# A change to a kernel

A Trainium2 kernel in Tile. Each change is traced through the code before it is run; then its result is given, and at the end why.

## The inputs

From the reference program:

~~~python
D_MODEL = 1024
BATCH = 1
SEQ = 512
DEPTH = 2
MIX_WIDTH = D_MODEL // 2
N_BRANCH = 3
NORM_EPS = 1e-6
SGU_GROUPS = 4
SGU_CHUNK = 128
SGU_WIDTH = MIX_WIDTH
SGU_GROUP_DIM = SGU_WIDTH // SGU_GROUPS
SWA_HEADS = 8
SWA_KV_HEADS = 2
SWA_HEAD_DIM = MIX_WIDTH // SWA_HEADS
SWA_GROUP = SWA_HEADS // SWA_KV_HEADS
WINDOW = 128
ROPE_THETA = 500000.0
ROPE_DIM = SWA_HEAD_DIM // 4
DN_HEADS = 4
DN_HEAD_DIM = MIX_WIDTH // DN_HEADS
DN_CONV = 4
DN_CHUNK = 64
D_FF = ((8 * D_MODEL // 3 + 255) // 256) * 256
IN_WIDTHS = (SGU_WIDTH, SGU_WIDTH,
             SWA_HEADS * SWA_HEAD_DIM, SWA_KV_HEADS * SWA_HEAD_DIM, SWA_KV_HEADS * SWA_HEAD_DIM,
             3 * MIX_WIDTH, MIX_WIDTH, DN_HEADS, DN_HEADS,
             N_BRANCH * D_MODEL)
IN_COLS = sum(IN_WIDTHS)
kernel_name = 'hybrid_gated_parallel_mixers'
_first_inputs = setup_inputs
~~~

The reference program's inputs, by name, type and shape:

~~~text
x: float32 [1, 512, 1024]
positions: int32 [1, 512]
attn_norm: float32 [2, 1024]
w_in: float32 [2, 1024, 6920]
sgu_ln_g: float32 [2, 512]
sgu_ln_b: float32 [2, 512]
sgu_w: float32 [2, 4, 128, 128]
sgu_b: float32 [2, 4, 128]
attn_sinks: float32 [2, 8]
dn_conv_w: float32 [2, 4, 1536]
dn_a_log: float32 [2, 4]
dn_dt_bias: float32 [2, 4]
dn_norm: float32 [2, 128]
w_branch: float32 [2, 3, 512, 1024]
w_out: float32 [2, 1024, 1024]
ffn_norm: float32 [2, 1024]
w_gate_up: float32 [2, 1024, 5632]
w_down: float32 [2, 2816, 1024]
final_norm: float32 [1024]
~~~

## The kernel

This version passes the check below. Parts that the changes do not touch are left out, as marked.

~~~python
import math
from contextlib import ExitStack
import numpy as np
import concourse.bass as bass
import concourse.tile as tile
from concourse import mybir
from concourse._compat import with_exitstack
F32 = mybir.dt.float32
F32R = mybir.dt.float32r
I32 = mybir.dt.int32
AF = mybir.ActivationFunctionType
ALU = mybir.AluOpType
PE = mybir.EngineType.PE
AX = mybir.AxisListType
P = 128
T = 512
NCH = T // P
D = 1024
KT = D // P
DEPTH = 2
FF = 2816
KF = FF // P
EPS = 1e-6
HEAD_PERM = [0, 4, 1, 5, 2, 6, 3, 7]
# ... lines 25 to 32 stand in the diff
    return math.ldexp(round(m * (1 << bits)), e - bits)
@with_exitstack
def hybrid_kernel(ctx, tc, x0, pos, wi, wkv, wb, wo, wg, wd, gn, convw, lng, lnb, sguw, sgub,
                  sinks, alog, dtb, dnn, out, depth=DEPTH, dbg=None):
    nc = tc.nc
    PSUM = bass.MemoryType.PSUM
    dbg = dbg or {}
    const = ctx.enter_context(tc.tile_pool(name="const", bufs=1))
    lay = ctx.enter_context(tc.tile_pool(name="lay", bufs=1))
    base = ctx.enter_context(tc.tile_pool(name="base", bufs=1))
    wst = ctx.enter_context(tc.tile_pool(name="wst", bufs=3))
    psum = ctx.enter_context(tc.tile_pool(name="psum", bufs=4, space=PSUM))
    dram = ctx.enter_context(tc.tile_pool(name="dram", bufs=1, space=bass.MemoryType.DRAM))
    uid = [0]
    def nm(s):
        uid[0] += 1
        return f"{s}_{uid[0]}"
    pools = {}
    def pg(tag, name, shape=(P, T), dt=F32):
        return pools["mix"].tile(list(shape), dt, tag=tag, name=nm(name), bufs=PAGES[tag])
    def rot(name):
        return base.tile([P, T], F32, tag="rot", name=nm(name), bufs=N_ROT)
# ... lines 55 to 61 stand in the diff
    nc.gpsimd.memset(ones, 1.0)
    def tri(name, pattern, base_, cm, cmp):
        t = cst([P, P], name)
        nc.gpsimd.affine_select(t, ones, pattern=pattern, compare_op=cmp, fill=0.0, base=base_,
                                channel_multiplier=cm)
        return t
    ident = tri("ident", [[1, P]], 0, -1, ALU.is_equal)
# ... lines 69 to 76 stand in the diff
        nc.gpsimd.affine_select(v, v, pattern=[[b, P // b], [0, b]],
                                compare_op=ALU.is_ge, fill=0.0, base=b - 1, channel_multiplier=-1)
        blk[b] = t
    lm = {}
    for b in LEVELS:
        t = cst([P, P], f"lm{b}")
        nc.gpsimd.tensor_tensor(t, blk[2 * b], blk[b], ALU.subtract)
# ... lines 84 to 95 stand in the diff
    nc.vector.memset(nhalf, -0.5)
    cosT = cst([P, NCH, 8], "cosT")
    sinT = cst([P, NCH, 8], "sinT")
    def rope_tables():
        with tc.tile_pool(name="rope", bufs=1) as rp:
# ... lines 101 to 132 left out
    def wload(src, n=1024):
# ... lines 134 to 152 left out
    def tm_group(srcs, width, xs):
        banks = [mm_bank() for _ in range(NCH)]
        for j, src in enumerate(srcs):
            wh, wl = wload(src, 2 * width)
            for c in range(NCH):
                tk = slice(c * P, (c + 1) * P)
                for kk in range(2):
                    xh, xl = xs[2 * j + kk]
                    sl = slice(kk * width, (kk + 1) * width)
                    o = banks[c][:, :width]
                    nc.tensor.matmul(o, lhsT=xh[:, tk], rhs=wh[:, sl], start=j == 0 and kk == 0, stop=False)
                    nc.tensor.matmul(o, lhsT=xh[:, tk], rhs=wl[:, sl], start=False, stop=False)
                    nc.tensor.matmul(o, lhsT=xl[:, tk], rhs=wh[:, sl], start=False, stop=j == 3 and kk == 1)
        return banks
# ... lines 167 to 171 left out
    class Norm:
        def __init__(self, gi, final=False):
            self.gi = gi
            self.final = final
            self.acc = rot("sqacc")
            self.xs = []
        def add(self, k, xt):
            g = gnt[:, self.gi, k:k + 1]
            if not self.final:
                xh, xl = split_hl(k)
                nc.scalar.activation(xh, xt, AF.Copy, scale=g)
                nc.vector.scalar_tensor_tensor(xl, xt, g, xh.bitcast(F32), ALU.mult, ALU.subtract)
                self.xs.append((xh, xl))
            if k == 0:
                nc.scalar.activation(self.acc, xt, AF.Square)
            else:
                sq = rot("sq")
                nc.scalar.activation(sq, xt, AF.Square)
                nc.gpsimd.tensor_tensor(self.acc, self.acc, sq, ALU.add)
        def finish(self):
            ps = bank("pa")
            for c in range(NCH):
                nc.tensor.matmul(ps[:, c:c + 1], lhsT=self.acc[:, c * P:(c + 1) * P], rhs=ones[:, 0:1],
                                 start=True, stop=True)
            ms = base.tile([P, NCH], F32, tag="ms", name=nm("ms"), bufs=2)
            nc.vector.tensor_scalar(ms, ps[:, :NCH], 1.0 / D, EPS, ALU.mult, ALU.add)
            self.rst = base.tile([P, NCH], F32, tag="rst", name=nm("rst"), bufs=2)
            nc.gpsimd.tensor_tensor(self.rst, ms, nhalf[:, :NCH], ALU.pow)
            dg = rot("dg")
            nc.vector.tensor_tensor(dg.rearrange("p (c t) -> p c t", c=NCH),
                                    ident.unsqueeze(1).broadcast_to([P, NCH, P]),
                                    self.rst.unsqueeze(2).broadcast_to([P, NCH, P]), ALU.mult)
            pr = bank("pa")
            nc.tensor.matmul(pr, lhsT=ones, rhs=dg, start=True, stop=True)
            self.rep = base.tile([P, T], F32, tag="rep", name=nm("rep"))
            nc.vector.tensor_copy(self.rep, pr)
    xscr = dram.tile([KT, P, T], F32, name="xscr")
    def dump(name, ap):
        if name in dbg:
            nc.sync.dma_start(dbg[name], ap)
    def layer(l, norm):
        xs = norm.xs
        rst, rep = norm.rst, norm.rep
        mix = tc.tile_pool(name=f"mix{l}", bufs=1, reuse_waits="tile")
        pools["mix"] = mix.__enter__()
        def lp(shape, name, src, pool=lay):
            t = pool.tile(shape, F32, tag=name, name=nm(name))
            nc.sync.dma_start(t, src)
            return t
        cw = lp([P, 12, 4], "cw", convw[l])
        snk = lp([P, 8], "snk", sinks[l])
# ... lines 223 to 231 stand in the diff
        nc.vector.tensor_scalar(rst8, rst, 0.125, None, ALU.mult)
        rsth = lay.tile([P, NCH], F32, tag="rsth", name=nm("rsth"))
        nc.vector.tensor_scalar(rsth, rst, 0.5, None, ALU.mult)
        def br_tiles():
            return ([pg("ax", "brH", dt=F32R) for i in range(4)], [pg("ax", "brL", dt=F32R) for i in range(4)])
        kraw = pg("kv", "kraw", [P, NCH, P])
        ba = lay.tile([P, NCH, 8], F32, tag="ba", name=nm("ba"))
        banks = tm_group([wkv[l, j] for j in range(4)], 264, xs)
        vt = pg("kv", "vt", [P, NCH, P])
        for c in range(NCH):
            r = rst[:, c:c + 1]
            nc.scalar.activation(kraw[:, c, :], banks[c][:, 0:128], AF.Copy, scale=r)
            nc.scalar.activation(vt[:, c, :], banks[c][:, 128:256], AF.Copy, scale=r)
            nc.vector.tensor_scalar(ba[:, c, :], banks[c][:, 256:264], r, None, ALU.mult)
        def small(name, n=16, bufs=1):
            return lay.tile([P, n], F32, tag=name, name=nm(name), bufs=bufs)
        def v44(t):
            return t.rearrange("p (c h) -> p c h", h=4)
        bet = small("bet")
        nc.vector.tensor_scalar(v44(bet), ba[:, :, 0:4], -1.0, 80.0, ALU.mult, ALU.min)
        nc.scalar.activation(bet, bet, AF.Exp)
# ... lines 253 to 275 left out
        gg = small("gg")
# ... lines 277 to 282 left out
        egc, ekd, ecd = ex[:, 0:16], ex[:, 16:32], ex[:, 32:48]
        negc = small("negc")
# ... lines 285 to 288 left out
        zg = [pg("zg", "zg", [P, T]) for c in range(NCH)]
        def dn_proj(gi):
            qk, vv = [], []
            for hl in range(2):
                h = 2 * gi + hl
                t2 = [pg("fm", "dk", [P, T]), pg("fm", "dq", [P, T])]
                tv = pg("fm", "dv", [P, T])
                for which, dst in ((1, t2[0]), (0, t2[1]), (2, tv)):
                    ti = which * 4 + h
                    ps = fm_tile(wi[l, CI_QKV + ti], xs)
                    pre = rot("pre")
                    nc.vector.tensor_tensor(pre, ps, rep, ALU.mult)
                    cv = rot("cv")
                    nc.vector.tensor_scalar(cv, pre, cw[:, ti, 3:4], None, ALU.mult)
                    for i in (2, 1, 0):
                        n = 3 - i
                        nc.vector.scalar_tensor_tensor(cv[:, n:], pre[:, :T - n], cw[:, ti, i:i + 1], cv[:, n:],
                                                       ALU.mult, ALU.add)
                    nc.scalar.activation(pre, cv, AF.Tanh, scale=0.5)
                    nc.vector.scalar_tensor_tensor(dst, pre, 1.0, cv, ALU.add, ALU.mult)
# ... lines 309 to 363 stand in the diff
                        nc.tensor.matmul(o[:, a, :], lhsT=qk[hl][0][:, tk], rhs=qk[hl][a][:, tk],
# ... lines 365 to 409 stand in the diff
                    py = bank("pd")
                    for hl in range(2):
                        nc.tensor.matmul(py[:, hl * P:(hl + 1) * P], lhsT=bm[:, hl, :], rhs=Tm[:, hl, :],
# ... lines 413 to 425 stand in the diff
                        for hl in range(2):
                            nc.tensor.matmul(pz[:, hl * P:(hl + 1) * P], lhsT=ys[:, hl, :], rhs=U[:, hl, :],
                                             start=True, stop=True)
                            nc.tensor.matmul(pz[0:64, 256 + hl * 64:256 + (hl + 1) * 64], lhsT=U[0:64, hl, 0:64],
                                             rhs=ys[0:64, hl, 0:64], start=True, stop=True)
# ... lines 431 to 490 stand in the diff
                                     start=True, stop=True)
                if c > 0:
                    nc.vector.tensor_tensor(o_, h2(pa), o_, ALU.add)
# ... lines 494 to 509 stand in the diff
            nc.vector.scalar_tensor_tensor(w, w, 1.0 / 0.044715, x, ALU.add, ALU.mult)
# ... lines 511 to 520 stand in the diff
                gv = pg("gv", "gv", [P, T])
                nc.scalar.activation(gv, banks[c], AF.Copy, scale=rst[:, c:c + 1])
                gelu2(gv)
                vns.append(gv)
            us = []
            for m in range(4):
                ps = fm_tile(wi[l, CI_U + m], xs)
                u = pg("ax", "u", [P, T])
# ... lines 529 to 538 stand in the diff
                nc.vector.bn_stats(st6, gv)
                mv = lay.tile([P, 2], F32, tag="mv", name=nm("mv"), bufs=2)
                nc.vector.bn_aggr(mv, st6)
                rs = lay.tile([P, 1], F32, tag="rs", name=nm("rs"), bufs=2)
                nc.vector.tensor_scalar(rs, mv[:, 1:2], 4 * EPS, None, ALU.add)
                nc.gpsimd.tensor_tensor(rs, rs, nhalf[:, 0:1], ALU.pow)
                nc.vector.tensor_scalar(gv, gv, mv[:, 0:1], rs, ALU.subtract, ALU.mult)
                nc.gpsimd.tensor_tensor(gv, gv, lg_, ALU.mult)
                nc.gpsimd.tensor_tensor(gv, gv, lb_, ALU.add)
# ... lines 548 to 554 left out
                tk = slice(c * P, (c + 1) * P)
# ... lines 556 to 558 left out
        def sgu_branch(mxs, aH, aL):
            for c in range(NCH):
                tk = slice(c * P, (c + 1) * P)
# ... lines 562 to 565 left out
        def q_proj():
            banks = tm_group([wi[l, CI_Q + j] for j in range(4)], 512, xs)
            qks = []
            for c in range(NCH):
                qk = pg("aq", "aq", [P, 8, 64])
                nc.scalar.activation(qk.rearrange("p h d -> p (h d)"), banks[c], AF.Copy,
                                     scale=rst8[:, c:c + 1])
                qks.append(qk)
            return qks
        def attention(qks):
# ... lines 576 to 588 left out
            for c in range(NCH):
# ... lines 590 to 606 left out
                for j in range(4):
# ... lines 608 to 624 left out
                    for a in range(2):
                        nc.scalar.activation(pr[:, a, :w], pr[:, a, :w], AF.Exp, bias=ng[:, a:a + 1],
                                             accum_out=rsum[:, a:a + 1])
# ... lines 628 to 638 left out
                with tc.manual_schedule(engines={PE}):
                    for j in range(4):
                        for a in range(2):
                            i = 2 * j + a
                            for bb in range(nb):
                                nc.tensor.matmul(po[:, i * 64:(i + 1) * 64], lhsT=PT[j][:, a * nb + bb, :],
                                                 rhs=vt[:, c0 + bb, a * 64:(a + 1) * 64],
                                                 start=bb == 0, stop=bb == nb - 1)
                ob = qk
                nc.vector.tensor_tensor(ob, po.rearrange("p (h d) -> p h d", h=8),
                                        den.unsqueeze(2).broadcast_to([P, 8, 64]), ALU.mult)
                obs.append(ob.rearrange("p h d -> p (h d)"))
            return obs
        def to_branch(srcs, bH, bL, c):
            tk = slice(c * P, (c + 1) * P)
            pt = bank("pa")
            for i, s in enumerate(srcs):
                nc.tensor.transpose(pt[:, i * P:(i + 1) * P], s, ident)
            for i in range(len(srcs)):
                nc.scalar.copy(bH[i][:, tk], pt[:, i * P:(i + 1) * P])
                nc.vector.tensor_tensor(bL[i][:, tk], pt[:, i * P:(i + 1) * P], bH[i][:, tk].bitcast(F32),
                                        ALU.subtract)
        merged = [None] * KT
        gts = {}
        def gate(bi, m, tag):
            pgt = fm_tile(wi[l, CI_G + bi * KT + m], xs)
            gt = pg(tag, "gt")
            with tc.high_priority():
# ... lines 667 to 669 left out
        def branch(bi, bH, bL, first):
            bx = list(zip(bH, bL))
            w = None
            for m in range(KT):
# ... lines 674 to 679 left out
                gt = gts[bi, m]
                with tc.high_priority():
# ... lines 682 to 684 left out
                    else:
                        nc.gpsimd.tensor_tensor(merged[m], merged[m], gt, ALU.add)
        def z_proj():
            banks = tm_group([wi[l, CI_Z + j] for j in range(4)], 512, xs)
            for c in range(NCH):
                z = zg[c]
                nc.scalar.activation(z, banks[c], AF.Tanh, scale=rsth[:, c:c + 1])
                nc.vector.scalar_tensor_tensor(z, z, 1.0, banks[c], ALU.add, ALU.mult)
                zv = z.rearrange("p (h e) -> p h e", h=4)
                nc.vector.scalar_tensor_tensor(zv, zv, rsth[:, c:c + 1], dn.unsqueeze(1).broadcast_to([P, 4, P]),
# ... lines 695 to 710 stand in the diff
                mxs = sgu(vns, us, ln)
            for m in range(KT):
                gate(0, m, "fm")
            for m in range(PAGES["gt"]):
                gate(1, m, "gt")
            H, L = box["A"] = br_tiles()
            with tc.high_priority(offset=PRIO):
                sgu_branch(mxs, H, L)
            branch(0, H, L, True)
            H, L = box["B"] = br_tiles()
            with tc.high_priority(offset=PRIO):
                for c in range(NCH):
                    to_branch([obs[c][:, i * P:(i + 1) * P] for i in range(4)], H, L, c)
            branch(1, H, L, False)
            for m in range(PAGES["gt"]):
                gate(2, m, "gt")
            H, L = box["C"] = br_tiles()
            with tc.high_priority(offset=PRIO):
                for gi in range(2):
                    for c in range(NCH):
                        to_branch([zg[c][:, (2 * gi + i) * P:(2 * gi + i + 1) * P] for i in range(2)],
                                  H[2 * gi:2 * gi + 2], L[2 * gi:2 * gi + 2], c)
            branch(2, H, L, False)
            for key in "ABC":
                for i in range(4):
# ... lines 736 to 742 stand in the diff
            ms_.append((mh, ml_))
        nx = Norm(2 * l + 1)
        xold = x0 if l == 0 else xscr
        for m in range(KT):
            ps = fm_tile(wo[l, m], ms_)
            xt = rot("xt")
            nc.sync.dma_start(xt, xold[m])
            nc.vector.tensor_tensor(xt, ps, xt, ALU.add)
            nc.sync.dma_start(xscr[m], xt)
            nx.add(m, xt)
        nx.finish()
        mix.__exit__(None, None, None)
        last = l == depth - 1
        with tc.tile_pool(name=f"ffn{l}", bufs=1, reuse_waits="tile") as fp:
            hx, rep2 = nx.xs, nx.rep
            act = []
            for i in range(KF):
                pgt = fm_tile(wg[l, 2 * i], hx)
                pup = fm_tile(wg[l, 2 * i + 1], hx)
                s = rot("s")
                nc.vector.tensor_tensor(s, pgt, rep2, ALU.mult)
                nc.scalar.activation(s, s, AF.Silu)
                nc.gpsimd.tensor_tensor(s, s, rep2, ALU.mult)
                nc.vector.tensor_tensor(s, pup, s, ALU.mult)
                ah = fp.tile([P, T], F32R, tag=f"aH{i}", name=nm("aH"))
                al_ = fp.tile([P, T], F32R, tag=f"aL{i}", name=nm("aL"))
                nc.scalar.copy(ah, s)
                nc.gpsimd.tensor_tensor(al_, s, ah.bitcast(F32), ALU.subtract)
                act.append((ah, al_))
            nn = Norm(2 * DEPTH if last else 2 * l + 2, final=last)
            xf = []
            for m in range(KT):
                pd = mm_bank()
                for j, (k0, k1) in enumerate(((0, 8), (8, 16), (16, 22))):
                    w = wload(wd[l, m, :, k0 * P:k1 * P], (k1 - k0) * P)
                    fm_acc(pd, w, 0, act[k0:k1], j == 0, j == 2)
                if last:
                    xt = fp.tile([P, T], F32, tag=f"xf{m}", name=nm("xf"))
                else:
                    xt = rot("xt")
                nc.sync.dma_start(xt, xscr[m])
                nc.vector.tensor_tensor(xt, pd, xt, ALU.add)
                if not last:
                    nc.sync.dma_start(xscr[m], xt)
                nn.add(m, xt)
                xf.append(xt)
            nn.finish()
            if last:
                for m in range(KT):
                    nc.vector.scalar_tensor_tensor(xf[m], xf[m], gnt[:, nn.gi, m:m + 1], nn.rep,
                                                   ALU.mult, ALU.mult)
                    nc.sync.dma_start(out[m], xf[m])
        return nn
    norm = Norm(0)
    for k in range(KT):
        xt = rot("xt")
        nc.sync.dma_start(xt, x0[k])
        norm.add(k, xt)
    norm.finish()
    rope_tables()
    for l in range(depth):
        norm = layer(l, norm)
def _tiles_fm(w):
    K, C = w.shape
    return w.reshape(K // P, P, C // P, P).transpose(2, 1, 0, 3).reshape(C // P, P, K)
def _tiles_tm(w):
    K, C = w.shape
    return w.reshape(K // (2 * P), 2, P, C).transpose(0, 2, 1, 3).reshape(K // (2 * P), P, 2 * C)
def _rep(a):
    return np.ascontiguousarray(np.broadcast_to(a[..., None, :], a.shape[:-1] + (P,) + a.shape[-1:]))
def _layout(x, positions, attn_norm, w_in, sgu_ln_g, sgu_ln_b, sgu_w, sgu_b, attn_sinks, dn_conv_w, dn_a_log,
            dn_dt_bias, dn_norm, w_branch, w_out, ffn_norm, w_gate_up, w_down, final_norm):
    L = w_in.shape[0]
    cuts = np.cumsum([0, 512, 512, 512, 128, 128, 1536, 512, 4, 4, 3072])
    perm = np.concatenate([np.arange(h * 64, (h + 1) * 64) for h in HEAD_PERM])
    wi, wkv, wb, wg, wd, wo = [], [], [], [], [], []
    for l in range(L):
        u, v, q, k, vb, qkv, z, be, a, gt = [w_in[l][:, cuts[i]:cuts[i + 1]] for i in range(10)]
        wi.append(np.concatenate([_tiles_fm(qkv), _tiles_fm(u), _tiles_tm(q[:, perm]), _tiles_tm(v), _tiles_tm(z),
                                  _tiles_fm(gt)]))
        wkv.append(_tiles_tm(np.concatenate([k, vb, be, a], axis=1)))
# ... lines 824 to 849 left out
def kernel(**inputs):
    import concourse.bacc as bacc
    from concourse.bass_utils import run_bass_kernel_spmd
    lay = _layout(**{k: np.asarray(v) for k, v in inputs.items()})
    nc = bacc.Bacc("TRN2", target_bir_lowering=False, num_devices=1)
    arrays, args = {}, []
    for name in _ORDER:
        a = np.ascontiguousarray(lay[name])
        arrays[f"in_{name}"] = a
        args.append(nc.dram_tensor(f"in_{name}", a.shape, mybir.dt.from_np(a.dtype), kind="ExternalInput").ap())
# ... lines 860 to 865 left out
~~~

## The check

Each version is built for the chip and then run in the instruction-level simulator with its race detector on. The run must end, and the outputs must be finite and agree with the reference within bounds. A version can fail by a data race, a semaphore race, a deadlock, NaN or inf, wrong values, a read of memory that it has not written, or a refusal by the build. The simulator fills memory that was never written with NaN and refuses most reads of bytes that still belong to an earlier tile. Tile gives a tile its slot at its first write; tiles of one tag take their slots in the order in which the code first writes them, while other ready work may be reordered; a deadlock over slots is found when the kernel is built.

## Change 1, to the kernel above

~~~diff
--- before.py
+++ after.py
@@ -25,8 +25,9 @@
 LEVELS = [16, 32]
 CI_QKV, CI_U, CI_Q, CI_V, CI_Z, CI_G = 0, 12, 16, 20, 24, 28
 N_CI = 52
-PAGES = {"kv": 2, "aq": 4, "fm": 12, "zg": 4, "gv": 4, "ax": 8, "lk": 8, "gt": 4}
-N_ROT = 6
+PAGES = {"kv": 2, "aq": 4, "fm": 12, "zg": 4, "gv": 4, "ax": 8, "la": 8, "kd": 4, "gt": 4}
+BANKS = {"pa": 1, "pd": 3}
+N_ROT = 5
 PRIO = 6000
 def f32_bits(v, bits):
     m, e = math.frexp(v)
@@ -55,7 +56,7 @@
     def mm_bank():
         return psum.tile([P, 512], F32, tag="mm", name=nm("mm"))
     def bank(tag):
-        return psum.tile([P, 512], F32, tag=tag, name=nm(tag), bufs=2)
+        return psum.tile([P, 512], F32, tag=tag, name=nm(tag), bufs=BANKS[tag])
     def cst(shape, name, dt=F32):
         return const.tile(shape, dt, name=name, tag=name)
     ones = cst([P, P], "ones")
@@ -69,8 +70,10 @@
     tri_le = tri("tri_le", [[1, P]], 0, -1, ALU.is_ge)
     tri_gt = tri("tri_gt", [[-1, P]], 0, 1, ALU.is_gt)
     blk = {}
+    tmp = tc.tile_pool(name="tmpc", bufs=1, reuse_waits="tile")
+    tmpc = tmp.__enter__()
     for b in (16, 32, 64):
-        t = cst([P, P], f"blk{b}")
+        t = cst([P, P], f"blk{b}") if b == 16 else tmpc.tile([P, P], F32, name=f"blk{b}")
         v = t.rearrange("p (n b) -> p n b", b=b)
         nc.gpsimd.affine_select(v, ones.rearrange("p (n b) -> p n b", b=b), pattern=[[-b, P // b], [0, b]],
                                 compare_op=ALU.is_ge, fill=0.0, base=0, channel_multiplier=1)
@@ -84,12 +87,13 @@
         nc.gpsimd.tensor_tensor(t, t, tri_le, ALU.mult)
         lm[b] = t
     amask = cst([P, 2, P], "amask")
-    zer = cst([P, P], "zer")
+    zer = tmpc.tile([P, P], F32, name="zer")
     nc.gpsimd.memset(zer, 0.0)
     nc.gpsimd.affine_select(amask[:, 0, :], zer, pattern=[[1, P]], compare_op=ALU.is_gt, fill=-1e30, base=0,
                             channel_multiplier=-1)
     nc.gpsimd.affine_select(amask[:, 1, :], zer, pattern=[[-1, P]], compare_op=ALU.is_ge, fill=-1e30, base=0,
                             channel_multiplier=1)
+    tmp.__exit__(None, None, None)
     half = cst([P, 16], "half")
     nc.vector.memset(half, 0.5)
     nhalf = cst([P, 16], "nhalf")
@@ -223,9 +227,6 @@
         al = lp([P, 4], "al", alog[l])
         db = lp([P, 4], "db", dtb[l])
         dn = lp([P, P], "dn", dnn[l])
-        wsT = lp([P, 4, P], "wsT", sguw[l])
-        bsr = lp([P, 4, P], "bsr", sgub[l])
-        nc.gpsimd.tensor_tensor(wsT, wsT, tri_le.unsqueeze(1).broadcast_to([P, 4, P]), ALU.mult)
         nsnk = lay.tile([P, 8], F32, tag="nsnk", name=nm("nsnk"))
         nc.vector.tensor_scalar(nsnk, snk, -1.0, None, ALU.mult)
         rst8 = lay.tile([P, NCH], F32, tag="rst8", name=nm("rst8"))
@@ -309,55 +310,61 @@
                 qk.append(t2)
                 vv.append(tv)
             return qk, vv
-        def dn_group(gi, qk, vv, wk):
-            hs = [2 * gi, 2 * gi + 1]
-            def wt(shape, name, bufs=1):
-                return wk.tile(shape, F32, tag=name, name=nm(name), bufs=bufs)
-            def h2(t):
-                return t[:, :256].rearrange("p (h i) -> p h i", h=2)
-            def bc(m):
-                return m.unsqueeze(1).broadcast_to([P, 2, P])
-            def colb(t, i):
-                return t[:, i:i + 2].unsqueeze(2).broadcast_to([P, 2, P])
-            blkscr = dram.tile([8, 16 * 1032], F32, name=nm("blkscr"), tag=f"blkscr{gi}")
-            las, kns, fqs = [], [], []
-            for c in range(NCH):
+        class Delta:
+            def __init__(self, gi, qk, vv, wk):
+                self.gi, self.qk, self.vv, self.wk = gi, qk, vv, wk
+                self.blkscr = dram.tile([8, 16 * 1032], F32, name=nm("blkscr"), tag=f"blkscr{gi}")
+                self.kd = [pg("kd", "kd") for _ in range(2)]
+                self.la, self.ss = [], []
+                self.S = [None]
+                self.U = {}
+            def wt(self, shape, name, bufs=1):
+                return self.wk.tile(shape, F32, tag=name, name=nm(name), bufs=bufs)
+            def col(self, c):
+                return 4 * c + 2 * self.gi
+            def prep(self, c):
+                wt, qk, vv = self.wt, self.qk, self.vv
                 tk = slice(c * P, (c + 1) * P)
-                col = [4 * c + h for h in hs]
+                col = self.col(c)
+                lg = wt([P, 2, P], "lg", 1)
+                pe_ = bank("pd")
+                for hl in range(2):
+                    nc.gpsimd.tensor_scalar(lg[:, hl, :], tri_gt, gg[:, col + hl:col + hl + 1], 1.0, ALU.mult, ALU.mult)
+                    nc.tensor.matmul(pe_[:, hl * P:(hl + 1) * P], lhsT=lg[:, hl, :], rhs=tri_le, start=True, stop=True)
+                dc = wt([P, 2, P], "dc", 2)
+                nc.scalar.activation(dc, h2(pe_), AF.Exp)
+                nc.gpsimd.tensor_tensor(dc, dc, bc(tri_le), ALU.mult)
+                pq = bank("pd")
+                for hl in range(2):
+                    nc.tensor.transpose(pq[:, hl * P:(hl + 1) * P], qk[hl][1][:, tk], ident)
+                ss = wt([P, 4], "ss", 8)
+                jk = wt([P, P], "ojk", 1)
+                for hl in range(2):
+                    nc.scalar.activation(jk, pq[:, hl * P:(hl + 1) * P], AF.Square, accum_out=ss[:, 2 + hl:3 + hl])
+                self.ss.append(ss)
+                yield
                 pt = bank("pd")
-                pq = bank("pd")
                 for hl in range(2):
                     nc.tensor.transpose(pt[:, hl * P:(hl + 1) * P], qk[hl][0][:, tk], ident)
                     nc.tensor.transpose(pt[:, 256 + hl * P:256 + (hl + 1) * P], vv[hl][:, tk], ident)
-                    nc.tensor.transpose(pq[:, hl * P:(hl + 1) * P], qk[hl][1][:, tk], ident)
-                ss = wt([P, 4], "ss", 4)
-                jk = wt([P, P], "ojk", 2)
                 for hl in range(2):
                     nc.scalar.activation(jk, pt[:, hl * P:(hl + 1) * P], AF.Square, accum_out=ss[:, hl:hl + 1])
-                    nc.scalar.activation(jk, pq[:, hl * P:(hl + 1) * P], AF.Square, accum_out=ss[:, 2 + hl:3 + hl])
                 nc.vector.tensor_scalar(ss, ss, 4 * EPS, None, ALU.add)
                 nk = wt([P, 2], "nk", 2)
                 nc.gpsimd.tensor_tensor(nk, ss[:, 0:2], half[:, :2], ALU.pow)
                 sj = wt([P, 2], "sj", 2)
                 nc.vector.reciprocal(sj, ss[:, 0:2])
-                nc.vector.tensor_tensor(sj, sj, bet[:, col[0]:col[0] + 2], ALU.mult)
+                nc.vector.tensor_tensor(sj, sj, bet[:, col:col + 2], ALU.mult)
                 kds = wt([P, 2], "kds", 2)
-                nc.vector.tensor_tensor(kds, sj, ekd[:, col[0]:col[0] + 2], ALU.mult)
-                fqs.append(ss)
-                kn = pg("lk", "kn", [P, 2, 2, P])
-                nc.vector.tensor_tensor(kn[:, 0], pt[:, 0:256].rearrange("p (h d) -> p h d", h=2), colb(kds, 0), ALU.mult)
-                nc.vector.tensor_tensor(kn[:, 1], pt[:, 256:512].rearrange("p (h d) -> p h d", h=2), colb(nk, 0), ALU.mult)
-                kns.append(kn)
-                lg = wt([P, 2, P], "lg", 1)
-                pe_ = bank("pd")
-                for hl in range(2):
-                    nc.gpsimd.tensor_scalar(lg[:, hl, :], tri_gt, gg[:, col[hl]:col[hl] + 1], 1.0, ALU.mult, ALU.mult)
-                    nc.tensor.matmul(pe_[:, hl * P:(hl + 1) * P], lhsT=lg[:, hl, :], rhs=tri_le, start=True, stop=True)
-                dc = wt([P, 2, P], "dc", 2)
-                nc.scalar.activation(dc, h2(pe_), AF.Exp)
-                nc.gpsimd.tensor_tensor(dc, dc, bc(tri_le), ALU.mult)
+                nc.vector.tensor_tensor(kds, sj, ekd[:, col:col + 2], ALU.mult)
+                for hl in range(2):
+                    nc.vector.tensor_scalar(self.kd[hl][:, tk], pt[:, hl * P:(hl + 1) * P], kds[:, hl:hl + 1], None,
+                                            ALU.mult)
+                    nc.scalar.activation(vv[hl][:, tk], pt[:, 256 + hl * P:256 + (hl + 1) * P], AF.Copy,
+                                         scale=nk[:, hl:hl + 1])
+                yield
                 pgm = bank("pd")
-                la = pg("lk", "la", [P, 2, 2, P])
+                la = pg("la", "la", [P, 2, 2, P])
                 for hl in range(2):
                     o = pgm[:, hl * 256:(hl + 1) * 256].rearrange("p (a i) -> p a i", a=2)
                     for a in range(2):
@@ -365,45 +372,45 @@
                                          start=True, stop=True)
                     nc.vector.scalar_tensor_tensor(la[:, hl], o, sj[:, hl:hl + 1], bc(dc[:, hl, :]),
                                                    ALU.mult, ALU.mult)
-                las.append(la)
-                nc.gpsimd.dma_start(blkscr[2 * c:2 * c + 2, :P * P].rearrange("h (j i) -> j h i", i=P), la[:, :, 0, :])
-            nx = wt([64, 16, 16], "nx")
-            nc.gpsimd.dma_start(nx, blkscr.rearrange("m (n r) -> m n r", r=2064)[:, :, 0:2048]
-                                .rearrange("m n (j x) -> (m n) j x", x=P)[:, :, 0:16])
-            nc.vector.tensor_scalar(nx, nx, -1.0, None, ALU.mult)
-            tb = wt([64, 16, 16], "tb")
-            nc.gpsimd.memset(tb, 0.0)
-            nc.gpsimd.memset(tb.rearrange("p a b -> p (a b)")[:, 0:256:17], 1.0)
-            prd = wt([64, 240], "prd")
-            for i in range(1, 16):
-                v = prd[:, :i * i].rearrange("p (c k) -> p c k", k=i)
-                nc.vector.tensor_tensor(v, tb[:, 0:i, 0:i].rearrange("p k c -> p c k"),
-                                        nx[:, 0:i, i].unsqueeze(1).broadcast_to([64, i, i]), ALU.mult)
-                nc.vector.tensor_reduce(tb[:, i, 0:i], v, axis=AX.X, op=ALU.add)
-            ub = wt([64, 16, 16], "ub")
-            nc.vector.tensor_copy(ub, tb.rearrange("p i c -> p c i"))
-            tcol = []
-            for t, n_ in ((tb, "t"), (ub, "u")):
-                sc_ = dram.tile([64, 256], F32, name=nm("sc" + n_), tag=f"sc{n_}{gi}")
-                nc.gpsimd.dma_start(sc_, t.rearrange("p a b -> p (a b)"))
-                cc = wt([P, 8, 16], n_ + "c")
-                nc.gpsimd.dma_start(cc, sc_.rearrange("(m n) (i c) -> (n i) m c", n=8, c=16))
-                tcol.append(cc)
-            yield
-            S = None
-            for c in range(NCH):
-                tk = slice(c * P, (c + 1) * P)
-                col = [4 * c + h for h in hs]
-                la, kn = las[c], kns[c]
-                def expand(cc, name):
-                    t = wt([P, 2, P], name, 2)
+                self.la.append(la)
+                nc.gpsimd.dma_start(self.blkscr[2 * c:2 * c + 2, :P * P].rearrange("h (j i) -> j h i", i=P),
+                                    la[:, :, 0, :])
+                yield
+            def blocks(self):
+                wt, gi = self.wt, self.gi
+                nx = wt([64, 16, 16], "nx")
+                nc.gpsimd.dma_start(nx, self.blkscr.rearrange("m (n r) -> m n r", r=2064)[:, :, 0:2048]
+                                    .rearrange("m n (j x) -> (m n) j x", x=P)[:, :, 0:16])
+                nc.vector.tensor_scalar(nx, nx, -1.0, None, ALU.mult)
+                tb = wt([64, 16, 16], "tb")
+                nc.gpsimd.memset(tb, 0.0)
+                nc.gpsimd.memset(tb.rearrange("p a b -> p (a b)")[:, 0:256:17], 1.0)
+                prd = wt([64, 240], "prd")
+                for i in range(1, 16):
+                    v = prd[:, :i * i].rearrange("p (c k) -> p c k", k=i)
+                    nc.vector.tensor_tensor(v, tb[:, 0:i, 0:i].rearrange("p k c -> p c k"),
+                                            nx[:, 0:i, i].unsqueeze(1).broadcast_to([64, i, i]), ALU.mult)
+                    nc.vector.tensor_reduce(tb[:, i, 0:i], v, axis=AX.X, op=ALU.add)
+                ub = nx
+                nc.vector.tensor_copy(ub, tb.rearrange("p i c -> p c i"))
+                self.cols = []
+                for t, n_ in ((tb, "t"), (ub, "u")):
+                    sc_ = dram.tile([64, 256], F32, name=nm("sc" + n_), tag=f"sc{n_}{gi}")
+                    nc.gpsimd.dma_start(sc_, t.rearrange("p a b -> p (a b)"))
+                    cc = wt([P, 8, 16], n_ + "c", 2)
+                    nc.gpsimd.dma_start(cc, sc_.rearrange("(m n) (i c) -> (n i) m c", n=8, c=16))
+                    self.cols.append(cc)
+            def solve(self, c):
+                wt, la = self.wt, self.la[c]
+                def expand(cc, name, bufs):
+                    t = wt([P, 2, P], name, bufs)
                     for hl in range(2):
                         nc.gpsimd.tensor_tensor(t[:, hl].rearrange("p (n b) -> p n b", b=16),
                                                 cc[:, 2 * c + hl, :].unsqueeze(1).broadcast_to([P, 8, 16]),
                                                 blk[16].rearrange("p (n b) -> p n b", b=16), ALU.mult)
                     return t
-                Tm = expand(tcol[0], "Tm")
-                U = expand(tcol[1], "U")
+                Tm = expand(self.cols[0], "Tm", 2)
+                U = expand(self.cols[1], "Uc", 1)
                 for b in (16, 32):
                     bm = wt([P, 2, P], "bm", 2)
                     nc.gpsimd.tensor_tensor(bm, la[:, :, 0, :], bc(lm[b]), ALU.mult)
@@ -413,13 +420,14 @@
                                          start=True, stop=True)
                     ys = wt([P, 2, P], "ys", 2)
                     nc.scalar.copy(ys, h2(py))
+                    yield
                     pz = bank("pd")
                     if b == 16:
                         for hl in range(2):
                             nc.tensor.matmul(pz[:, hl * P:(hl + 1) * P], lhsT=U[:, hl, :], rhs=ys[:, hl, :],
                                              start=True, stop=True)
                         nc.vector.tensor_tensor(Tm, Tm, h2(pz), ALU.subtract)
-                        U = wt([P, 2, P], "U", 2)
+                        U = wt([P, 2, P], "U", 4)
                         for hl in range(2):
                             nc.vector.transpose(U[:, hl, :], Tm[:, hl, :])
                     else:
@@ -431,60 +439,67 @@
                         nc.vector.tensor_tensor(Tm[0:64, :, 0:64], Tm[0:64, :, 0:64],
                                                 pz[0:64, 256:384].rearrange("p (h i) -> p h i", h=2), ALU.subtract)
                         nc.vector.tensor_tensor(U, U, h2(pz), ALU.subtract)
+                    yield
                 py = bank("pd")
                 for hl in range(2):
                     nc.tensor.matmul(py[64:128, hl * 64:(hl + 1) * 64], lhsT=la[0:64, hl, 0, 64:128],
                                      rhs=Tm[0:64, hl, 0:64], start=True, stop=True)
                 ys = wt([P, 2, P], "ys", 2)
                 nc.scalar.copy(ys[64:128, :, 0:64], py[64:128, 0:128].rearrange("p (h i) -> p h i", h=2))
+                yield
                 pz = bank("pd")
                 for hl in range(2):
                     nc.tensor.matmul(pz[0:64, hl * 64:(hl + 1) * 64], lhsT=ys[64:128, hl, 0:64],
                                      rhs=U[64:128, hl, 64:128], start=True, stop=True)
                 nc.vector.tensor_scalar(U[0:64, :, 64:128], pz[0:64, 0:128].rearrange("p (h i) -> p h i", h=2),
                                         -1.0, None, ALU.mult)
-                if c == 0 and gi == 0:
+                self.U[c] = U
+                if c == 0 and self.gi == 0:
                     dump("U", U)
                     dump("la", la)
+                yield
+            def scan(self, c):
+                wt, qk, la, U, S = self.wt, self.qk, self.la[c], self.U[c], self.S[c]
+                tk = slice(c * P, (c + 1) * P)
+                col = self.col(c)
+                nv = [self.vv[hl][:, tk] for hl in range(2)]
                 if c > 0:
                     pk = bank("pd")
-                    x_ = wt([P, 2, P], "x")
                     for hl in range(2):
                         nc.tensor.matmul(pk[:, hl * P:(hl + 1) * P], lhsT=qk[hl][0][:, tk], rhs=S[:, hl, :],
                                          start=True, stop=True)
                     for hl in range(2):
-                        nc.vector.scalar_tensor_tensor(x_[:, hl, :], pk[:, hl * P:(hl + 1) * P],
-                                                       negc[:, col[hl]:col[hl] + 1], kn[:, 1, hl, :],
-                                                       ALU.mult, ALU.add)
-                else:
-                    x_ = kn[:, 1]
+                        nc.vector.scalar_tensor_tensor(nv[hl], pk[:, hl * P:(hl + 1) * P],
+                                                       negc[:, col + hl:col + hl + 1], nv[hl], ALU.mult, ALU.add)
+                    yield
                 pY = bank("pd")
                 for hl in range(2):
-                    nc.tensor.matmul(pY[:, hl * P:(hl + 1) * P], lhsT=U[:, hl, :], rhs=x_[:, hl, :],
-                                     start=True, stop=True)
-                y = wt([P, 2, P], "y", 1)
+                    nc.tensor.matmul(pY[:, hl * P:(hl + 1) * P], lhsT=U[:, hl, :], rhs=nv[hl], start=True, stop=True)
+                y = la[:, :, 0, :]
                 nc.scalar.copy(y, h2(pY))
-                Sp = S
+                yield
                 if c < NCH - 1:
                     pS = bank("pd")
                     for hl in range(2):
-                        nc.tensor.matmul(pS[:, hl * P:(hl + 1) * P], lhsT=kn[:, 0, hl, :], rhs=y[:, hl, :],
+                        nc.tensor.matmul(pS[:, hl * P:(hl + 1) * P], lhsT=self.kd[hl][:, tk], rhs=y[:, hl, :],
                                          start=True, stop=True)
-                    Sn = wt([P, 2, P], "S", 2)
+                    Sn = wt([P, 2, P], "S", 3)
                     if c == 0:
                         nc.vector.tensor_copy(Sn, h2(pS))
                     else:
                         for hl in range(2):
-                            nc.vector.scalar_tensor_tensor(Sn[:, hl, :], S[:, hl, :], ecd[:, col[hl]:col[hl] + 1],
+                            nc.vector.scalar_tensor_tensor(Sn[:, hl, :], S[:, hl, :], ecd[:, col + hl:col + hl + 1],
                                                            pS[:, hl * P:(hl + 1) * P], ALU.mult, ALU.add)
-                    S = Sn
-                o_ = wt([P, 2, P], "o", 2)
+                    self.S.append(Sn)
+                    yield
+                o_ = U
                 if c > 0:
                     pq = bank("pd")
                     for hl in range(2):
-                        nc.tensor.matmul(pq[:, hl * P:(hl + 1) * P], lhsT=qk[hl][1][:, tk], rhs=Sp[:, hl, :],
+                        nc.tensor.matmul(pq[:, hl * P:(hl + 1) * P], lhsT=qk[hl][1][:, tk], rhs=S[:, hl, :],
                                          start=True, stop=True)
-                    nc.vector.tensor_tensor(o_, h2(pq), colb(egc, col[0]), ALU.mult)
+                    nc.vector.tensor_tensor(o_, h2(pq), colb(egc, col), ALU.mult)
+                    yield
                 pa = bank("pd")
                 for hl in range(2):
                     nc.tensor.matmul(pa[:, hl * P:(hl + 1) * P], lhsT=la[:, hl, 1, :], rhs=y[:, hl, :],
@@ -494,16 +509,33 @@
                 else:
                     nc.scalar.copy(o_, h2(pa))
                 ms = wt([P, 2], "oms", 2)
-                jk = wt([P, P], "ojk", 2)
+                jk = wt([P, P], "ojk", 1)
                 for hl in range(2):
                     nc.scalar.activation(jk, o_[:, hl, :], AF.Square, accum_out=ms[:, hl:hl + 1])
                 f = wt([P, 2], "of", 2)
                 nc.vector.tensor_scalar(ms, ms, 1.0 / P, None, ALU.mult)
-                nc.vector.scalar_tensor_tensor(f, fqs[c][:, 2:4], 4 * P * EPS, ms, ALU.mult, ALU.add)
+                nc.vector.scalar_tensor_tensor(f, self.ss[c][:, 2:4], 4 * P * EPS, ms, ALU.mult, ALU.add)
                 nc.gpsimd.tensor_tensor(f, f, nhalf[:, :2], ALU.pow)
                 for hl in range(2):
-                    zh = zg[c][:, hs[hl] * P:(hs[hl] + 1) * P]
+                    h = 2 * self.gi + hl
+                    zh = zg[c][:, h * P:(h + 1) * P]
                     nc.vector.scalar_tensor_tensor(zh, o_[:, hl, :], f[:, hl:hl + 1], zh, ALU.mult, ALU.mult)
+                yield
+        def h2(t):
+            return t[:, :256].rearrange("p (h i) -> p h i", h=2)
+        def bc(m):
+            return m.unsqueeze(1).broadcast_to([P, 2, P])
+        def colb(t, i):
+            return t[:, i:i + 2].unsqueeze(2).broadcast_to([P, 2, P])
+        def interleave(*gens):
+            gens = [g for g in gens if g is not None]
+            while gens:
+                for g in list(gens):
+                    if next(g, StopIteration) is StopIteration:
+                        gens.remove(g)
+        def chain(*gens):
+            for g in gens:
+                yield from g
         def gelu2(x):
             w = rot("gw")
             nc.scalar.activation(w, x, AF.Square)
@@ -511,10 +543,13 @@
             nc.scalar.activation(w, w, AF.Tanh, scale=0.044715 * math.sqrt(2.0 / math.pi))
             nc.vector.scalar_tensor_tensor(x, w, 1.0, x, ALU.add, ALU.mult)
         def uv_proj():
-            lg_ = pg("ax", "lng", [P, T])
-            lb_ = pg("ax", "lnb", [P, T])
-            nc.sync.dma_start(lg_, lng[l])
-            nc.sync.dma_start(lb_, lnb[l])
+            par = []
+            for name, src, shape in (("lng", lng, [P, T]), ("lnb", lnb, [P, T]), ("wsT", sguw, [P, 4, P]),
+                                     ("bsr", sgub, [P, 4, P])):
+                t = pg("ax", name, shape)
+                nc.sync.dma_start(t, src[l])
+                par.append(t)
+            nc.gpsimd.tensor_tensor(par[2], par[2], tri_le.unsqueeze(1).broadcast_to([P, 4, P]), ALU.mult)
             banks = tm_group([wi[l, CI_V + j] for j in range(4)], 512, xs)
             vns = []
             for c in range(NCH):
@@ -529,10 +564,10 @@
                 nc.vector.tensor_tensor(u, ps, rep, ALU.mult)
                 gelu2(u)
                 us.append(u)
-            return vns, us, (lg_, lb_)
+            return vns, us, par
         def sgu(vns, us, ln):
             mxs = []
-            lg_, lb_ = ln
+            lg_, lb_, wsT, bsr = ln
             for c in range(NCH):
                 gv = vns[c]
                 st6 = lay.tile([P, 6], F32, tag="st6", name=nm("st6"), bufs=2)
@@ -695,16 +730,22 @@
                                                ALU.mult, ALU.mult)
         box = {}
         with tc.tile_pool(name=f"dw{l}", bufs=1, reuse_waits="tile") as dw:
-            f0 = dn_proj(0)
-            f1 = dn_proj(1)
+            def hp():
+                return tc.high_priority(offset=PRIO)
+            d = []
+            for gi in range(2):
+                f = dn_proj(gi)
+                with hp():
+                    d.append(Delta(gi, *f, dw))
+                    interleave(*[d[gi].prep(c) for c in range(NCH)])
+                    d[gi].blocks()
             z_proj()
-            with tc.high_priority(offset=PRIO):
-                for _ in dn_group(0, *f0, dw):
-                    pass
-                for _ in dn_group(1, *f1, dw):
-                    pass
+            with hp():
+                interleave(d[0].solve(0), d[1].solve(0))
+                for c in range(NCH):
+                    interleave(*[g for e in d for g in (e.scan(c), e.solve(c + 1) if c + 1 < NCH else None)])
             qks = q_proj()
-            with tc.high_priority(offset=PRIO):
+            with hp():
                 obs = attention(qks)
             vns, us, ln = uv_proj()
             with tc.high_priority(offset=PRIO):
@@ -736,7 +777,7 @@
                     dump(f"out{key.lower()}{i}", box[key][0][i].bitcast(F32))
         ms_ = []
         for k in range(KT):
-            mh = pg("lk", "mH", dt=F32R)
+            mh = pg("la", "mH", dt=F32R)
             ml_ = pg("aq" if k < 4 else "gv", "mL", dt=F32R)
             nc.scalar.activation(mh, merged[k], AF.Copy, scale=0.5)
             nc.vector.scalar_tensor_tensor(ml_, merged[k], 0.5, mh.bitcast(F32), ALU.mult, ALU.subtract)
~~~

### Trace

1. The hunks in order.
 - Constants: tag `lk` (8) becomes `la` (8) plus `kd` (4); `BANKS` gives `pa` 1 and `pd` 3; `N_ROT` goes from 6 to 5.
 - `bank(tag)`: buffer count now comes from `BANKS`.
 - `blk32`, `blk64`, `zer`: moved to a temporary pool `tmpc`, closed after `amask`.
 - `layer`: `wsT` and `bsr` leave `lay`.
 - `dn_group` becomes class `Delta` with generators `prep`, `solve`, `scan` and method `blocks`. It touches dw tags `lg` 1, `dc` 2, `ss` 8, `ojk` 1, `nk`/`sj`/`kds` 2, `Uc` 1, `U` 4, `S` 3, and all `pd` banks. `kn` is replaced by `kd` pages plus in-place writes of `vv`.
 - `scan`: `y` overwrites `la[:, :, 0, :]`, `nv` is written in place, `o_ = U`.
 - Helpers `interleave`, `chain` are added; `h2`, `bc`, `colb` are moved out of `dn_group`.
 - `uv_proj`/`sgu`: four `ax` pages for parameters, carried in `ln`.
 - Driver: prep of four chunks in `interleave`, then `blocks`, `z_proj`, `solve`, `scan`.
 - `mH` uses `la`.

2. PSUM total. `mm` takes the pool's 4, `pa` 1, `pd` 3: 8 tiles of [P, 512] fp32, one 2 KiB bank each. The Trainium skill's PSUM page gives 8 banks per partition, so they fit exactly.

3. Temporary constants. Are `blk[32]`, `blk[64]` or `zer` read after `tmp.__exit__`? `lm` is built from `blk[2*b]` and `blk[b]` for b = 16, 32 before the exit, and `amask` is filled before it. Later printed code reads only `blk[16]` and `lm[b]`, and `blk16` stays in `const`. No stale read is visible.

4. Page counts. `fm`: four heads with dk, dq, dv make 12. `kd`: 2 per group, 4. `la`: 4 chunks by 2 groups, 8, then 8 `mH`. `ax`: 4 parameters plus 4 `u`, 8. Space: pages grow by 8 KiB for `kd`; `wsT`/`bsr` give back 4 KiB, `rot` 2, constants 1.5, and the small tags of dw largely cancel. Net growth is small.

5. New names. `h2`, `bc`, `colb` are defined after the class but before the driver calls any method. `self.cols` is set in `blocks`, ahead of `solve`. `self.S[c]` is read when `scan(c)` first runs; index 0 is `None` and `scan(c-1)` appended index c. `self.U[c]` is set by `solve(c)`, finished in the previous interleave. Every name has a writer before its reader.

6. `prep` run by hand. `interleave(*[d[gi].prep(c) for c in range(NCH)])` takes one `next` from each of four generators per round. Round 1 therefore traces segment 1 of c = 0, 1, 2, 3; round 2 segment 2 of all four; and so on.
 Segment 1 of c writes banks `pe_`, then `pq`, and tiles `lg`, `dc`, `ss`, `jk`.
 Segment 2 writes `pt`, segment 3 writes `pgm`.
 First-write order of tag `pd` in group 0 is thus pe0, pq0, pe1, pq1, pe2, pq2, pe3, pq3, pt0, pt1, pt2, pt3, pgm0, ...

7. Lifetime of `jk`. `jk = wt([P, P], "ojk", 1)` is made in segment 1 and written by `activation(jk, pq[...], AF.Square, ...)`. After the `yield` the same local is written again in segment 2: `activation(jk, pt[:, hl * P:(hl + 1) * P], AF.Square, accum_out=ss[:, hl:hl + 1])`. A tile's release depends on all its accessors, so jk0 keeps the only `ojk` slot until the squares that read pt0 have run.
 Question: can jk1 take the slot earlier? No: there is one buffer, and jk0 has accessors still to come.

8. What jk1 blocks. pq1's only readers are the two squares of c = 1 that write jk1. With jk1 without a slot, those squares cannot issue and pq1 cannot be released. The same holds for pq2 with jk2 and pq3 with jk3, which follow jk1 in tag order.
 Question: can pt0 be written regardless, so that jk0 ends? pt0 stands after pq3 in the order of tag `pd`, and there are three slots.

9. Slots of `pd` in numbers.
 - pe0, pq0: slots 0 and 1. pe0 drains into dc0, pq0 into jk0; both are freed.
 - pe1 drains into dc1 and is freed. pq1 takes a slot and holds it.
 - pe2 takes a slot. Its reader is `activation(dc, h2(pe_), AF.Exp)` into dc2. `dc` has two buffers; dc0 and dc1 are read in segment 3 (`bc(dc[:, hl, :])`), so dc2 waits for pgm0, and pe2 is held.
 - pq2 takes the third slot and is held for jk2.
 - pe3 finds no slot. pq3 and pt0 are behind it.
 The cycle is: jk1 waits for jk0's release; that waits for the squares on pt0; pt0 waits behind pe3 for a `pd` bank; the banks wait on pq1, whose readers wait for jk1.

10. Could reordering break it? Other ready work may move, but tiles of one tag keep their order, so pt0 cannot pass pe3 and pq3. Does the result rest on `dc`? Suppose `dc` never blocked: pq1, pq2, pq3 would still fill all three banks before pt0. `high_priority` changes only order among ready instructions, and here every continuation needs one of the held slots. The mm and `pa` banks are separate tags and cannot serve. This is met in group 0, before `blocks` and before any solve.

11. The `chain` helper, which would run generators one after another, is defined, but the printed driver never calls it for prep. All four chunks really are in lockstep.

12. Remaining places. `solve`: `Uc` has one buffer for two groups. Uc of d[1] waits for the pz of d[0] that reads `U`; that pz comes after py of d[1], which needs only `bm` and `Tm`, and its bank drains into `ys` (2 buffers). At most one bank stays held, so there is no cycle. `ys`: each group's next `ys` comes after the matmul reading its previous one.

13. `scan`. `y = la[:, :, 0, :]` overwrites data last read by `solve(c)`, already traced; the tile dependencies order the write after those reads, including the DMA to `blkscr`. `o_ = U` is written after pY's matmul has read `U`. `ojk` is used within one segment there, so its single slot rotates.
 `ub = nx`: the copy from `tb` overwrites `nx` after the last product has read it. These places hold.

14. Weighing. The first fault is the slot cycle of steps 7 to 9: it lies in the first prep interleave, does not depend on timing, and closes on every order that keeps tag order. No printed operand or space count points to an earlier refusal. The forecast is a deadlock, reported while the kernel is built.

Verdict before the run: it deadlocks (chance of passing: 3 in 100).

### Result

The version deadlocked.

~~~text
DeadlockException: Deadlock detected!
Tile tb_275_1348 (needed by I-1349, InstMemset from kernel.py::386) is waiting for a slot of tag 'tb' of pool 'dw0' (bufs=1); all of that tag's slots are held by tb_175_877.
Tile dc_140_736 (needed by I-737, InstActivation from kernel.py::335) is waiting for a slot of tag 'dc' of pool 'dw0' (bufs=2); all of that tag's slots are held by dc_128_704, dc_134_720.
Tile lg_226_1169 (needed by I-1171, InstTensorScalarPtr from kernel.py::332) is waiting for a slot of tag 'lg' of pool 'dw0' (bufs=1); all of that tag's slots are held by lg_144_746.
Tile ojk_137_727 (needed by I-728, InstActivation from kernel.py::343) is waiting for a slot of tag 'ojk' of pool 'dw0' (bufs=1); all of that tag's slots are held by ojk_131_711.
Tile pd_145_747 (needed by I-749, InstMatmult from kernel.py::333) is waiting for a slot of tag 'pd' of pool 'psum' (bufs=3); all of that tag's slots are held by pd_135_723, pd_139_731, pd_141_739.
Tile gt_730_3208 (needed by I-3209, InstTensorTensor from kernel.py::702) is waiting for a slot of tag 'fm' of pool 'mix0' (bufs=12); all of that tag's slots are held by dk_102_572, dk_181_920, dk_202_1043, dk_81_449, dq_103_573, dq_182_921, dq_203_1044, dq_82_450, dv_104_574, dv_183_922, dv_204_1045, dv_83_451.
Tile pa_823_3782 (needed by I-3783, InstMatmult from kernel.py::691) is waiting for a slot of tag 'pa' of pool 'psum' (bufs=1); all of that tag's slots are held by pa_822_3769.
Tile brH_814_3761 (needed by I-3774, InstTensorCopy from kernel.py::693) is waiting for a slot of tag 'ax' of pool 'mix0' (bufs=8); all of that tag's slots are held by brH_786_3585, brH_787_3586, brH_788_3587, brH_789_3588, brL_790_3589, brL_791_3590, brL_792_3591, brL_793_3592.
Tile mm_746_3313 (needed by I-3320, InstMatmult from kernel.py::150) is waiting for a slot of tag 'mm' of pool 'psum' (bufs=4); all of that tag's slots are held by mm_726_3177, mm_731_3211, mm_736_3245, mm_741_3279.
[cut]
~~~

## Trying a fix

Steps 7 to 9 found this: ojk_131 keeps ojk_137 out, and pd_135 (pe2), pd_139 (pq2) and the held pq1 fill pd. Beyond ojk, `dc` and `sj` have two buffers but span segments, so four lockstep chunks would still cycle: pe2, pe3 and pt2 would fill pd ahead of pgm0.

~~~diff
--- before.py
+++ after.py
@@ -348,4 +348,5 @@
                     nc.tensor.transpose(pt[:, hl * P:(hl + 1) * P], qk[hl][0][:, tk], ident)
                     nc.tensor.transpose(pt[:, 256 + hl * P:256 + (hl + 1) * P], vv[hl][:, tk], ident)
+                jk = wt([P, P], "ojk", 1)
                 for hl in range(2):
                     nc.scalar.activation(jk, pt[:, hl * P:(hl + 1) * P], AF.Square, accum_out=ss[:, hl:hl + 1])
@@ -738,5 +739,6 @@
                 with hp():
                     d.append(Delta(gi, *f, dw))
-                    interleave(*[d[gi].prep(c) for c in range(NCH)])
+                    for c in range(0, NCH, 2):
+                        interleave(d[gi].prep(c), d[gi].prep(c + 1))
                     d[gi].blocks()
             z_proj()
~~~

Each `ojk` tile now ends in its own segment. Two chunks at a time fit the two buffers of `dc` and `sj`, and both chunks' pgm banks come before pe2, so no bank waits on a later one. No space is added. Risks are the tight total and a hidden fault in solve or scan; there S has three slots for four overlapping states, but pq of group 0 can still get a bank and release one. Chance of passing: 82 in 100.

The patched version passed the check.

The run bears out the two edits together, not either alone, nor the second cycle forecast for four chunks; nothing was run on a chip. The patch cures the fault and keeps the generators, giving up the four-chunk overlap in `prep`. The first try's "pd_135 (pe2), pd_139 (pq2)" is wrong: pd_135_723 is pq1, pd_139_731 is pe2, and pq2 is pd_141_739. No further place to mend shows in the printed code.

## Why change 1 failed

Tile releases a slot after the last accessor of its tile and keeps first-write order within a tag, so a tile kept across a `yield` holds its slot while every other generator of the round is traced; the check's statement and the message support both. Before the change, `dn_group` traced one chunk completely before the next: its squares of `pt` and `pq` stood together, and `dc` and `sj` were last read in that same chunk, ahead of the next chunk's banks.

On a chip. The build stops while the instructions are being ordered, so no program exists and nothing reaches a chip.

The trace in hindsight. Steps 7 to 9 decided it, and step 9's bank count agrees with the message. Recounted, the eight PSUM banks, the twelve `fm` pages and step 10's case without `dc` also hold; that case was not run. The patched version leaves `solve` and `scan` as they were and passes, so steps 12 and 13 come out right in their conclusion that no cycle closes there; step 12's limit of one held bank was not measured. It also keeps the temporary constants and adds no space, so its pass supports steps 3 and 4, although step 4 never added its total up in full.

To carry over. When generators are interleaved, take each tile that one of them keeps across a `yield`, count how many are alive in one round against its tag's `bufs`, and check that the PSUM banks feeding the blocked ones leave a slot for the step that frees the first.
